# A change to a kernel

A Trainium2 kernel in Tile for eight cores. Each change is traced through the code before it is run; then its result is given, and at the end why.

## The inputs

From the reference program:

~~~python
D_MODEL = 2048
BATCH = 1
SEQ = 512
DEPTH = 1
HEAD_DIM = 64
N_HEADS_A = 16
N_HEADS_B = 16
N_KV_B = 2
REP_B = N_HEADS_B // N_KV_B
D_A = N_HEADS_A * HEAD_DIM
D_B = N_HEADS_B * HEAD_DIM
D_KV_B = N_KV_B * HEAD_DIM
D_MIX = D_A + D_B
IN_COLS = 3 * D_A + D_B + 2 * D_KV_B
N_ALIBI = N_HEADS_A + N_HEADS_B
DILATED_CFG = ((128, 1), (512, 4), (2048, 16))
SWA_WINDOW = 128
BLK = 128
D_FF = -(-(8 * D_MODEL) // (3 * 256)) * 256
EPS = 1e-6
kernel_name = "hybrid_dilated_swa_sink_alibi"
_drawn_inputs = setup_float32
def setup_float32(seed: int = 0) -> dict:
    key = jax.random.key(0)
    ks = jax.random.split(key, 12)
    f32 = jnp.float32
    x = jax.random.normal(ks[0], (BATCH, SEQ, D_MODEL), f32)
    attn_norm = 1.0 + 0.05 * jax.random.normal(ks[1], (DEPTH, D_MODEL), f32)
    w_in = jax.random.normal(ks[2], (DEPTH, D_MODEL, IN_COLS), f32) * D_MODEL ** -0.5
    sinks = 0.5 * jax.random.normal(ks[3], (DEPTH, N_HEADS_B), f32)
    out_norm_a = 1.0 + 0.05 * jax.random.normal(ks[4], (DEPTH, D_A), f32)
    out_norm_b = 1.0 + 0.05 * jax.random.normal(ks[5], (DEPTH, D_B), f32)
    w_out = jax.random.normal(ks[6], (DEPTH, D_MIX, D_MODEL), f32) * D_MIX ** -0.5
    ffn_norm = 1.0 + 0.05 * jax.random.normal(ks[7], (DEPTH, D_MODEL), f32)
    w_gate = jax.random.normal(ks[8], (DEPTH, D_MODEL, D_FF), f32) * D_MODEL ** -0.5
    w_up = jax.random.normal(ks[9], (DEPTH, D_MODEL, D_FF), f32) * D_MODEL ** -0.5
    w_down = jax.random.normal(ks[10], (DEPTH, D_FF, D_MODEL), f32) * D_FF ** -0.5
    final_norm = 1.0 + 0.05 * jax.random.normal(ks[11], (D_MODEL,), f32)
    return {"x": x, "attn_norm": attn_norm, "w_in": w_in, "sinks": sinks,
            "out_norm_a": out_norm_a, "out_norm_b": out_norm_b, "w_out": w_out,
            "ffn_norm": ffn_norm, "w_gate": w_gate, "w_up": w_up, "w_down": w_down,
            "final_norm": final_norm}
def setup_float32(seed=0):
    import zlib
    import numpy as np
    out = dict(_drawn_inputs(seed))
    spreads = {}
    factors = {}
    for name, (base, spread) in spreads.items():
        noise = np.random.default_rng([zlib.crc32(name.encode()), seed]).standard_normal(out[name].shape)
        drawn = base * np.exp(spread * noise) if base else spread * noise
        out[name] = __import__('jax').numpy.asarray(drawn.astype(out[name].dtype))
    for name, factor in factors.items():
        out[name] = (out[name] * factor).astype(out[name].dtype)
    return out
def setup_inputs():
    return {k: jnp.asarray(v).astype(jnp.bfloat16) for k, v in setup_float32(0).items()}
~~~

## The kernel

This version passes the check below. Parts that the changes do not touch are left out, as marked.

~~~python
import contextlib
import numpy as np
from concourse import mybir
import concourse.bass as bass
from concourse.masks import make_identity
ALL = ("core_a", "core_b", "hbm")
BF = mybir.dt.bfloat16
F32 = mybir.dt.float32
ACT = mybir.ActivationFunctionType
ALU = mybir.AluOpType
AX = mybir.AxisListType
ET = mybir.EngineType
EPS = 1e-6
NEG = -1e30
D = 2048
# ... lines 16 to 27 left out
def tables():
# ... lines 29 to 31 left out
    mult = ((dist <= 128).astype(np.float64) + (dist % 4 == 0) + (dist % 16 == 0)) * (dist >= 0)
    lnm = np.where(mult > 0, np.log(np.maximum(mult, 1e-9)), NEG).astype(np.float32)
# ... lines 34 to 37 left out
    return lnm, np.broadcast_to(sl[:, None, :], (8, 128, 4)).astype(np.float32).copy()
def weave(dense, light):
    n, m = len(dense), len(light)
    i = 0
    for j, f in enumerate(light):
        f()
        upto = (j + 1) * n // m
        while i < upto:
            dense[i]()
            i += 1
    while i < n:
        dense[i]()
        i += 1
def kernel(tc, ins, outs):
    nc = tc.nc
    G = [list(range(8))]
    x = ins["x"][0]
    w_in = ins["w_in"][0]
    out = outs[0][0]
    lnm_np, sl_np = tables()
    lnm_d = nc.inline_tensor(lnm_np, name="lnm")
    sl_d = nc.inline_tensor(sl_np, name="slopes")
    def after(later, earlier):
# ... lines 61 to 67 stand in the diff
        attn = attn_cm.__enter__()
        psum = st.enter_context(tc.psum_pool(name="ps", bufs=1))
        early_cm = tc.sbuf_pool(name="early", bufs=1)
        early = early_cm.__enter__()
        nbufs = {"mm": 3, "S": 2, "PT": 2, "po": 1}
        def bank(tag, shape, dt=F32):
            return psum.tile(shape, dt, tag=tag, name=tag, bufs=nbufs[tag])
        GX = pool.tile([128, 8, 1040], BF, name="GX")
        GK = pool.tile([128, 8, 192], BF, name="GK")
# ... lines 77 to 87 stand in the diff
            sem = sems.pop(0)
            inc = cc.remote_dma_broadcast_einops(dst.bitcast(F32), src.bitcast(F32), remote_sem=sem, repeat=pattern,
                                                 sizes=sizes)
# ... lines 91 to 120 stand in the diff
            nc.sync.dma_start(out=wkv[:, 8 * kc:8 * kc + 8, :], in_=wv[:, 8 * kc:8 * kc + 8, 4096:4352])
# ... lines 122 to 137 stand in the diff
                    d = nc.sync.dma_start(out=w[:, 8 * q:8 * q + 8, :],
# ... lines 139 to 144 stand in the diff
        make_identity(nc, idf[:])
        onf = pool.tile([128, 128], F32, name="onf")
        nc.vector.memset(onf[:], 1.0)
        onb = pool.tile([128, 1], BF, name="onb")
        nc.vector.memset(onb[:], 1.0)
        mhalf = pool.tile([128, 4], F32, name="mhalf")
        nc.vector.memset(mhalf[:], -0.5)
        gc = pool.tile([128, 20], F32, name="gc")
        def rstd_from(dst, src, n):
            w = int(np.prod(dst.shape[1:]))
            nc.gpsimd.tensor_scalar(out=dst, in0=src, scalar1=1.0 / n, scalar2=EPS, op0=ALU.mult, op1=ALU.add)
            nc.gpsimd.tensor_tensor(out=dst, in0=dst, in1=mhalf[:, 0:w], op=ALU.pow)
        def bc_rows(dst, rstd, n):
            ps = bank("S", [128, 128 * n])
            for t in range(n):
                dg = rot.tile([128, 128], F32, name="dg")
                nc.vector.tensor_scalar(out=dg[:], in0=idf[:], scalar1=rstd[:, t:t + 1], scalar2=None, op0=ALU.mult)
                nc.tensor.matmul(ps[:, t * 128:(t + 1) * 128], onf[:], dg[:], start=True, stop=True)
            nc.scalar.copy(out=dst, in_=ps[:])
        nc.gpsimd.iota(dist, pattern=[[-1, 512]], base=384, channel_multiplier=1,
                       allow_small_or_imprecise_dtypes=True)
# ... lines 166 to 174 stand in the diff
                                        op0=ALU.mult)
                nc.gpsimd.affine_select(out=mB[h][:], in_=mB[h][:], compare_op=ALU.is_ge, fill=NEG, base=128,
# ... lines 177 to 183 stand in the diff
        qTb, kTb = [attn.tile([128, 512], BF, name=n) for n in ("qTb", "kTb")]
        vB = attn.tile([128, 256], BF, name="vB")
        acc = {}
        def x_tr(kc, hf):
            def f():
                tp = bank("PT", [128, 4, 256], BF)
                for k in range(4):
                    for t in range(2):
                        nc.tensor.transpose(tp[:, k, t * 128:(t + 1) * 128],
                                            xs[:, 2 * hf + t, (4 * kc + k) * 128:(4 * kc + k + 1) * 128], idb[:])
# ... lines 194 to 214 stand in the diff
                    acc["qk"], acc["v"] = bank("mm", [128, 2, 256]), bank("mm", [128, 2, 128])
                qk, v = acc["qk"], acc["v"]
                for k in range(4 * kc, 4 * kc + 4):
                    r = xT[:, k, 256 * hf:256 * hf + 256]
                    nc.tensor.matmul(qk[:, 0, :], wA[0][:, k, :], r, start=k == 0, stop=k == 15, skip_group_check=True)
                    nc.tensor.matmul(qk[:, 1, :], wA[1][:, k, :], r, start=False, stop=k == 15, skip_group_check=True)
                    for t in range(2):
                        nc.tensor.matmul(v[:, t, :], xT[:, k, 256 * hf + t * 128:256 * hf + (t + 1) * 128],
                                         wA[2][:, k, :], start=(k == 0 and t == 0), stop=k == 15,
# ... lines 224 to 230 stand in the diff
                    for t in range(2):
                        nc.scalar.mul(vA[:, 256 * hf + t * 128:256 * hf + (t + 1) * 128], v[:, t, :],
                                      rstd1[:, 2 * hf + t:2 * hf + t + 1])
            return f
        wkk = early.tile([128, 16, 2, 64], BF, name="wkk")
        wvv = early.tile([128, 16, 64], BF, name="wvv")
        xTo = early.tile([128, 16, 128], BF, name="xTo")
        skv = attn.tile([128, 192], BF, name="skv")
        def kv_prep():
            gpid = nc.gpsimd.partition_id()
            grp = gpid // 4
            tl = gpid % 4
            for kc in range(2):
                ks = slice(8 * kc, 8 * kc + 8)
                for dup in range(2):
                    nc.gpsimd.tensor_copy(out=wkk[:, ks, dup, :], in_=wkv[:, ks, bass.ds(grp * 64, 64)])
                nc.gpsimd.tensor_copy(out=wvv[:, ks, :], in_=wkv[:, ks, bass.ds(grp * 64 + 128, 64)])
                nc.gpsimd.tensor_copy(out=xTo[:, ks, :], in_=xT[:, ks, bass.ds(tl * 128, 128)])
        def kv_mm():
            ps = bank("mm", [128, 192])
            for k in range(16):
                nc.tensor.matmul(ps[:, 0:128], wkk[:, k, :, :].rearrange("p a b -> p (a b)"), xTo[:, k, :],
                                 start=k == 0, stop=k == 15, skip_group_check=True)
                nc.tensor.matmul(ps[:, 128:192], xTo[:, k, :], wvv[:, k, :], start=False, stop=k == 15,
                                 skip_group_check=True)
            nc.vector.tensor_copy(out=skv[:], in_=ps[:])
            bcast(GK[:], skv[:], "R p f -> S p R f")
        def kv_take():
            grp = nc.vector.partition_id() // 4
            nc.vector.tensor_tensor(out=kTb[:].rearrange("p (t f) -> p t f", t=4), in0=GK[:, bass.ds(grp * 4, 4), 0:128],
                                    in1=r1bc[:].rearrange("p (t f) -> p t f", t=4), op=ALU.mult)
            nc.vector.tensor_tensor(out=vB[:].rearrange("p (t f) -> p t f", t=4), in0=GK[:, bass.ds(grp * 4, 4), 128:192],
                                    in1=rstd1[:].unsqueeze(2).to_broadcast([128, 4, 64]), op=ALU.mult)
        def q_b(c, hf):
            def f():
                if c == 0:
                    acc["qb"] = bank("mm", [128, 256])
                for k in range(8 * c, 8 * c + 8):
                    nc.tensor.matmul(acc["qb"][:], wA[3][:, k, :], xT[:, k, 256 * hf:256 * hf + 256], start=k == 0,
                                     stop=k == 15)
                if c == 1:
                    hs = slice(256 * hf, 256 * hf + 256)
                    nc.vector.scalar_tensor_tensor(out=qTb[:, hs], in0=acc["qb"][:], scalar=0.125, in1=r1bc[:, hs],
                                                   op0=ALU.mult, op1=ALU.mult)
            return f
        trig = {}
        def attention(is_a, hf):
            q, k, v = (qT, kT, vA) if is_a else (qTb, kTb, vB)
            go, gcol = (0, 16) if is_a else (520, 17)
            st8 = {}
            def s1(t):
                def f():
# ... lines 283 to 312 stand in the diff
                    k0, nb, nk, Ps = st8[t]
                    pt = bank("PT", [128, 2, nk], BF)
                    for h in range(2):
                        for b in range(nb):
                            nc.tensor.transpose(pt[:, h, b * 128:(b + 1) * 128], Ps[h][:, b * 128:(b + 1) * 128], idb[:])
                    pts = attn.tile([128, 2, 512], BF, name="pts", bufs=2)
                    nc.vector.tensor_copy(out=pts[:, 0, 0:nk], in_=pt[:, 0, :])
                    nc.scalar.copy(out=pts[:, 1, 0:nk], in_=pt[:, 1, :])
                    st8[t] = (k0, nb, pts)
                return f
            def s3(t):
                def f():
                    k0, nb, pts = st8[t]
                    if t % 2 == 0:
                        st8["sq"] = attn.tile([128, 256], BF, name="sq", bufs=2)
                        st8["sd"] = attn.tile([128, 2, 130], BF, name="sd", bufs=4)
                    sq, sd = st8["sq"], st8["sd"]
                    po = bank("po", [128, 128])
                    for h in range(2):
                        hp = slice(64 * h, 64 * h + 64)
                        for b in range(nb):
                            kb = k0 + b
                            vv = (v[:, kb * 128 + 64 * h:kb * 128 + 64 * h + 64] if is_a
                                  else v[:, kb * 64:kb * 64 + 64])
                            nc.tensor.matmul(po[hp, :], vv, pts[:, h, b * 128:(b + 1) * 128], start=b == 0,
                                             stop=b == nb - 1)
                    i = t % 2
                    nc.scalar.activation(out=sq[:, 128 * i:128 * i + 128], in_=po[:], func=ACT.Square)
                    nc.vector.tensor_scalar(out=sd[:, i, 0:128], in0=po[:], scalar1=gc[:, gcol:gcol + 1], scalar2=None,
                                            op0=ALU.mult)
                return f
            def s4():
                sq, sd = st8["sq"], st8["sd"]
                pq = bank("S", [128, 2])
                for i in range(2):
                    nc.tensor.matmul(pq[:, i:i + 1], sq[:, 128 * i:128 * i + 128], onb[:], start=True, stop=True)
                nc.scalar.copy(out=sd[:, :, 128:130].bitcast(F32).rearrange("p t o -> p (t o)"), in_=pq[:])
# ... lines 350 to 358 stand in the diff
                def f():
                    if i == 0:
                        st8[t] = bank("mm", [128, 2, 256])
                    for r in range(8):
                        o = 520 * i + 130 * t
# ... lines 364 to 402 stand in the diff
            for t in (2 * hf, 2 * hf + 1):
                nc.vector.reduce_sum(out=rstd2[:, t:t + 1],
                                     in_=G2[:, :, t, 256:258].bitcast(F32).rearrange("p r o -> p (r o)"), axis=AX.X)
            ts = slice(2 * hf, 2 * hf + 2)
            rstd_from(rstd2[:, ts], rstd2[:, ts], D)
            bc_rows(r2bc[:, hf, :], rstd2[:, ts], 2)
        def up(j, hf, lp, wr):
            st8 = {}
            def rhs(k):
                return G2[:, k // 2, 2 * hf:2 * hf + 2, (k % 2) * 128:(k % 2) * 128 + 128]
            def mm(i, k0):
                def f():
                    if i == 0 and k0 == 0:
                        st8["p"] = bank("mm", [128, 2, 256] if j < 5 else [128, 1, 256])
                    w = wr if j == 5 else wgu[("w_gate", "w_up")[i], j // 2]
                    for k in range(k0, k0 + 8):
                        lw = w[:, k, :] if j == 5 else w[:, k, (j % 2) * 128:(j % 2) * 128 + 128]
                        nc.tensor.matmul(st8["p"][:, i, :].rearrange("p (t f) -> p t f", t=2), lw, rhs(k),
                                         start=k == 0, stop=k == 15)
                return f
            def fin():
                p = st8["p"]
                n = 128 if j < 5 else 64
                sl = lp.tile([128, 256], BF, name="sl")
                ac = lp.tile([128, 256], BF, name="ac", bufs=3)
                hs = slice(256 * hf, 256 * hf + 256)
# ... lines 429 to 443 left out
                else:
                    bcast(AR[:, :, hs], ac[0:64], "R (a b) f -> S (R a) b f", {"a": 16, "b": 4})
            ps = [mm(0, 0), mm(0, 8)] + ([mm(1, 0), mm(1, 8)] if j < 5 else [])
            last = ps.pop()
            return ps + [lambda: (last(), fin())]
        s3 = pool.tile([128, 4, 258], BF, name="s3")
        rf = pool.tile([128, 4], F32, name="rf")
        def down(t, lp, wd):
            pd = bank("mm", [128, 256])
            ts = slice(t * 128, (t + 1) * 128)
            for j in range(5):
                for r in range(8):
                    nc.tensor.matmul(pd[:], AC[:, j, r, ts], wd[:, j, r, :], start=(j == 0 and r == 0), stop=False)
            for b in range(4):
                nc.tensor.matmul(pd[:], AR[:, b, ts], wd[:, 5, b, :], start=False, stop=b == 3)
            x2 = lp.tile([128, 256], F32, name="x2")
            nc.vector.tensor_tensor(out=x2[:], in0=pd[:], in1=x1[:, t, :], op=ALU.add)
            junk = rot.tile([128, 1024], BF, name="junk", bufs=2)
            nc.scalar.activation(out=junk[:, 0:256], in_=x2[:], func=ACT.Square, accum_out=s3[:, t, 256:258].bitcast(F32))
            nc.vector.tensor_tensor(out=s3[:, t, 0:256], in0=x2[:], in1=gf[:], op=ALU.mult)
            bcast(GX[:, :, 258 * t:258 * t + 258], s3[:, t, :], "R p f -> S p R f")
        def finish(t, lp):
            nc.vector.reduce_sum(out=rf[:, t:t + 1],
                                 in_=GX[:, :, 258 * t + 256:258 * t + 258].bitcast(F32).rearrange("p r o -> p (r o)"),
                                 axis=AX.X)
            rstd_from(rf[:, t:t + 1], rf[:, t:t + 1], D)
            ot = lp.tile([128, 8, 256], BF, name="ot")
# ... lines 471 to 541 stand in the diff
~~~

## The check

Each version is built for the chip and then run in the instruction-level simulator with its race detector on. The run must end, and the outputs must be finite and agree with the reference within bounds. A version can fail by a data race, a semaphore race, a deadlock, NaN or inf, wrong values, a read of memory that it has not written, or a refusal by the build. The simulator fills memory that was never written with NaN and refuses most reads of bytes that still belong to an earlier tile. Tile gives a tile its slot at its first write; tiles of one tag take their slots in the order in which the code first writes them, while other ready work may be reordered; a deadlock over slots is found when the kernel is built.

## Change 1, to the kernel above

~~~diff
--- before.py
+++ after.py
@@ -61,7 +61,7 @@
         tc.add_manual_dep(later.ins, earlier.ins.name,
                           mybir.DependencyInfo(mybir.DependencyClass.Sync, mybir.DependencyReason.DATA), reason="order")
     with contextlib.ExitStack() as st:
-        st.enter_context(tc.manual_schedule(engines={ET.PE}))
+        st.enter_context(tc.manual_schedule(engines={ET.PE, ET.DVE, ET.Activation, ET.Pool, ET.SP}))
         pool = st.enter_context(tc.sbuf_pool(name="sb", bufs=1))
         rot = st.enter_context(tc.sbuf_pool(name="rot", bufs=3))
         attn_cm = tc.sbuf_pool(name="attn", bufs=1, side="right")
@@ -77,11 +77,14 @@
         G2 = pool.tile([128, 8, 4, 258], BF, name="G2")
         AC = pool.tile([128, 5, 8, 512], BF, name="AC")
         AR = pool.tile([128, 4, 512], BF, name="AR")
-        flat = AC[:].rearrange("p j r f -> p (j r f)")
-        xs = flat[:, 0:8192].rearrange("p (t d) -> p t d", t=4)
-        xT = flat[:, 8192:16384].rearrange("p (k s) -> p k s", k=16)
+        wd = pool.tile([128, 6, 8, 256], BF, name="wd")
+        wdf = wd[:].rearrange("p j r f -> p (j r f)")
+        xs = wdf[:, 0:8192].rearrange("p (t d) -> p t d", t=4)
+        wkv = wdf[:, 8192:12288].rearrange("p (k c) -> p k c", k=16)
+        xT = AC[:].rearrange("p j r f -> p (j r f)")[:, 0:8192].rearrange("p (k s) -> p k s", k=16)
+        g2f = G2[:].rearrange("p r t f -> p (r t f)")
         cc = st.enter_context(
-            tc.collective(replica_groups=G, shared_outs=[t[:] for t in (GX, GK, G2, AC, AR)], sems=23)
+            tc.collective(replica_groups=G, shared_outs=[t[:] for t in (GX, GK, G2, AC, AR)], sems=25)
         )
         sems = list(cc.sems)
         def bcast(dst, src, pattern, sizes=None):
@@ -91,30 +94,37 @@
             trig = cc.last_trigger
             cc.wait_inc(sem, inc, acquire=[dst])
             return trig
-        pid = nc.sync.partition_id()
         xv = x.rearrange("(t p) d -> p t d", p=128)
-        wA = [early.tile([128, 16, 128], BF, name=f"wA{i}") for i in range(4)]
-        wkv = flat[:, 16384:20480].rearrange("p (k c) -> p k c", k=16)
+        wA = [g2f[:, 2048 * i:2048 * i + 2048].rearrange("p (k c) -> p k c", k=16) for i in range(3)]
+        wA.append(early.tile([128, 16, 128], BF, name="wqb")[:])
         wv = w_in.rearrange("(k p) c -> p k c", p=128)
         gains = early.tile([20, 128], BF, name="gains")
         aux = AR[:].rearrange("p b f -> p (b f)").bitcast(F32)
         lnm, dist = aux[:, 0:512], aux[:, 512:1024]
         slc = pool.tile([128, 4], F32, name="slc")
         snk = pool.tile([128, 2], BF, name="snk")
-        for kc in range(4):
+        def ld_x0(kc):
             nc.sync.dma_start(out=xs[:, 0:2, kc * 512:(kc + 1) * 512], in_=xv[:, 0:2, kc * 512:(kc + 1) * 512])
-            if kc == 0:
-                nc.scalar.dma_start(out=gains[0:16, :], in_=ins["attn_norm"][0].rearrange("(k p) -> k p", p=128))
-                nc.scalar.dma_start(out=gains[16:17, :], in_=ins["out_norm_a"][:, :])
-                nc.scalar.dma_start(out=gains[17:18, :], in_=ins["out_norm_b"][:, :])
-                nc.scalar.dma_start(out=gains[18:20, :], in_=ins["ffn_norm"][0].rearrange("(k p) -> k p", p=128))
+        def ld_wa(kc):
             for i in range(3):
                 nc.sync.dma_start(out=wA[i][:, 4 * kc:4 * kc + 4, :],
                                   in_=wv[:, 4 * kc:4 * kc + 4, bass.ds(pid * 128 + 1024 * i, 128)])
-            if kc == 1:
-                nc.sync.dma_start(out=lnm, in_=lnm_d[:, :])
-                nc.sync.dma_start(out=slc[:], in_=sl_d[bass.ds(pid, 1), :, :].rearrange("o p f -> (o p) f"))
-                nc.sync.dma_start(out=snk[:], in_=ins["sinks"][:, :].to_broadcast([128, 2]))
+        ld_x0(0)
+        nc.scalar.dma_start(out=gains[0:16, :], in_=ins["attn_norm"][0].rearrange("(k p) -> k p", p=128))
+        nc.scalar.dma_start(out=gains[16:17, :], in_=ins["out_norm_a"][:, :])
+        nc.scalar.dma_start(out=gains[17:18, :], in_=ins["out_norm_b"][:, :])
+        nc.scalar.dma_start(out=gains[18:20, :], in_=ins["ffn_norm"][0].rearrange("(k p) -> k p", p=128))
+        pid = nc.sync.partition_id()
+        ld_wa(0)
+        ld_x0(1)
+        ld_wa(1)
+        ld_x0(2)
+        ld_x0(3)
+        ld_wa(2)
+        ld_wa(3)
+        nc.sync.dma_start(out=lnm, in_=lnm_d[:, :])
+        nc.sync.dma_start(out=slc[:], in_=sl_d[bass.ds(pid, 1), :, :].rearrange("o p f -> (o p) f"))
+        nc.sync.dma_start(out=snk[:], in_=ins["sinks"][:, :].to_broadcast([128, 2]))
         for kc in range(2):
             nc.sync.dma_start(out=xs[:, 2:4, kc * 1024:(kc + 1) * 1024], in_=xv[:, 2:4, kc * 1024:(kc + 1) * 1024])
         for kc in range(2):
@@ -122,16 +132,19 @@
         for kc in range(2):
             nc.sync.dma_start(out=wA[3][:, 8 * kc:8 * kc + 8, :],
                               in_=wv[:, 8 * kc:8 * kc + 8, bass.ds(pid * 128 + 3072, 128)])
+        wo = pool.tile([128, 16, 256], BF, name="wo")
         xo = pool.tile([128, 4, 256], BF, name="xo")
-        nc.sync.dma_start(out=xo[:], in_=xv[:, :, bass.ds(pid * 256, 256)])
-        wo = pool.tile([128, 16, 256], BF, name="wo")
-        nc.sync.dma_start(out=wo[:], in_=ins["w_out"][0].rearrange("(k p) c -> p k c", p=128))
         gf = pool.tile([128, 256], BF, name="gf")
-        nc.sync.dma_start(out=gf[:], in_=ins["final_norm"][:].rearrange("(o c) -> o c", o=1).to_broadcast([128, 256]))
+        def ld_wo():
+            for q in range(2):
+                nc.sync.dma_start(out=wo[:, 8 * q:8 * q + 8, :],
+                                  in_=ins["w_out"][0].rearrange("(k p) c -> p k c", p=128)[:, 8 * q:8 * q + 8, :])
+            nc.sync.dma_start(out=xo[:], in_=xv[:, :, bass.ds(pid * 256, 256)])
+            nc.sync.dma_start(out=gf[:], in_=ins["final_norm"][:].rearrange("(o c) -> o c", o=1).to_broadcast([128, 256]))
         wgu = {}
-        def load_up_block(b, p, gate=None):
+        def load_up_block(b, p, gate, names=("w_gate", "w_up")):
             lo, hi = 256 * b, min(704, 256 * b + 256)
-            for n in ("w_gate", "w_up"):
+            for n in names:
                 w = p.tile([128, 16, hi - lo], BF, name=f"{n}{b}", bufs=1)
                 wgu[n, b] = w
                 for q in range(2):
@@ -139,6 +152,8 @@
                                           in_=ins[n][0].rearrange("(k p) c -> p k c", p=128)[:, 8 * q:8 * q + 8, lo:hi])
                     if gate is not None:
                         after(d, gate)
+        warm = pool.tile([128, 512], BF, name="warm")
+        nc.vector.memset(warm[:], 0.5)
         idb = pool.tile([128, 128], BF, name="idb")
         make_identity(nc, idb[:])
         idf = pool.tile([128, 128], F32, name="idf")
@@ -166,9 +181,14 @@
         mA = [attn.tile([128, 512], F32, name=f"mA{h}") for h in range(2)]
         mB = [attn.tile([128, 256], F32, name=f"mB{h}") for h in range(2)]
         nsk = pool.tile([128, 2], F32, name="nsk")
+        LB0 = [attn.tile([128, 129], F32, name=f"LB0{h}") for h in range(2)]
+        LB = [[attn.tile([128, 257], F32, name=f"LB{h}{i}") for i in range(2)] for h in range(2)]
         def biases():
             nc.vector.tensor_scalar(out=nsk[:], in0=snk[:], scalar1=-1.0, scalar2=None, op0=ALU.mult)
             for h in range(2):
+                nc.vector.tensor_copy(out=LB0[h][:, 128:129], in_=nsk[:, h:h + 1])
+                for i in range(2):
+                    nc.vector.tensor_copy(out=LB[h][i][:, 256:257], in_=nsk[:, h:h + 1])
                 nc.vector.scalar_tensor_tensor(out=mA[h][:], in0=dist, scalar=slc[:, h:h + 1], in1=lnm,
                                                op0=ALU.mult, op1=ALU.add)
                 nc.gpsimd.tensor_scalar(out=mB[h][:], in0=dist[:, 256:512], scalar1=slc[:, 2 + h:3 + h], scalar2=None,
@@ -177,7 +197,7 @@
                                         pattern=[[-1, 256]], channel_multiplier=1)
                 nc.gpsimd.affine_select(out=mB[h][:], in_=mB[h][:], compare_op=ALU.is_ge, fill=NEG, base=-1,
                                         pattern=[[1, 256]], channel_multiplier=-1)
-        ssq = pool.tile([128, 4, 2], F32, name="ssq")
+        ssq = pool.tile([128, 4, 4], F32, name="ssq")
         rstd1 = pool.tile([128, 4], F32, name="rstd1")
         r1bc = attn.tile([128, 512], F32, name="r1bc")
         qT, kT, vA = [attn.tile([128, 512], BF, name=n) for n in ("qTa", "kTa", "vA")]
@@ -194,21 +214,24 @@
                 for k in range(4):
                     kk = 4 * kc + k
                     o = xT[:, kk, 256 * hf:256 * hf + 256]
-                    if k % 2 == 0 or hf == 1:
+                    if k < 2 or (hf == 1 and k == 2):
                         nc.vector.tensor_scalar(out=o, in0=tp[:, k, :], scalar1=gc[:, kk:kk + 1], scalar2=None,
                                                 op0=ALU.mult)
                     else:
                         nc.scalar.mul(o, tp[:, k, :], gc[:, kk:kk + 1])
-                if kc % 2 == 1:
-                    for t in range(2):
-                        junk = rot.tile([128, 1024], BF, name="junk", bufs=2)
-                        nc.scalar.activation(out=junk[:], in_=xs[:, 2 * hf + t, (kc - 1) * 512:(kc + 1) * 512],
-                                             func=ACT.Square, accum_out=ssq[:, 2 * hf + t, kc // 2:kc // 2 + 1])
-                if kc == 3:
-                    ts = slice(2 * hf, 2 * hf + 2)
-                    nc.vector.reduce_sum(out=rstd1[:, ts], in_=ssq[:, ts, :], axis=AX.X)
-                    rstd_from(rstd1[:, ts], rstd1[:, ts], D)
             return f
+        def x_sq(hf, kc, n):
+            for t in range(2):
+                junk = rot.tile([128, 1024], BF, name="junk", bufs=2)
+                nc.scalar.activation(out=junk[:, 0:512 * n], in_=xs[:, 2 * hf + t, kc * 512:(kc + n) * 512],
+                                     func=ACT.Square, accum_out=ssq[:, 2 * hf + t, kc:kc + 1])
+        def x_rstd(hf):
+            ts = slice(2 * hf, 2 * hf + 2)
+            if hf == 0:
+                nc.vector.reduce_sum(out=rstd1[:, ts], in_=ssq[:, ts, :], axis=AX.X)
+            else:
+                nc.vector.reduce_sum(out=rstd1[:, ts], in_=ssq[:, ts, 0:3:2], axis=AX.X)
+            rstd_from(rstd1[:, ts], rstd1[:, ts], D)
         def qkv_a(kc, hf):
             def f():
                 if kc == 0:
@@ -224,7 +247,6 @@
                                          skip_group_check=True)
                 if kc == 3:
                     hs = slice(256 * hf, 256 * hf + 256)
-                    bc_rows(r1bc[:, hs], rstd1[:, 2 * hf:2 * hf + 2], 2)
                     nc.vector.scalar_tensor_tensor(out=qT[:, hs], in0=qk[:, 0, :], scalar=0.125, in1=r1bc[:, hs],
                                                    op0=ALU.mult, op1=ALU.mult)
                     nc.vector.tensor_tensor(out=kT[:, hs], in0=qk[:, 1, :], in1=r1bc[:, hs], op=ALU.mult)
@@ -283,30 +305,42 @@
                     k0 = 0 if is_a else max(0, t - 1)
                     nb = t + 1 - k0
                     nk = nb * 128
-                    st8[t] = (k0, nb, nk, [])
+                    nm = rot.tile([128, 2], F32, name="nm", bufs=4)
+                    ss = rot.tile([128, 2], F32, name="ss", bufs=4)
+                    sps, Ls, Ps = [], [], []
                     for h in range(2):
                         hp = slice(64 * h, 64 * h + 64)
                         sp = bank("S", [128, 512])
                         nc.tensor.matmul(sp[:, 0:nk], q[hp, t * 128:(t + 1) * 128], k[hp, k0 * 128:k0 * 128 + nk],
                                          start=True, stop=True)
-                        L = attn.tile([128, 513], F32, name="L", bufs=4)
-                        nm = rot.tile([128, 1], F32, name="nm", bufs=8)
-                        ss = rot.tile([128, 1], F32, name="ss", bufs=8)
+                        sps.append(sp)
+                    for h in range(2):
                         if is_a:
+                            L = attn.tile([128, 512], F32, name="L", bufs=4)
                             bias, init, ne = mA[h][:, 512 - nk:512], 3e38, nk
                         else:
+                            L = LB0[h] if t == 0 else LB[h][t % 2]
                             bias, init, ne = mB[h][:, 256 - nk:256], nsk[:, h:h + 1], nk + 1
-                            nc.gpsimd.tensor_copy(out=L[:, nk:nk + 1], in_=nsk[:, h:h + 1])
-                        nc.vector.tensor_tensor_reduce(out=L[:, 0:nk], in0=sp[:, 0:nk], in1=bias, scale=-1.0,
-                                                       scalar=init, op0=ALU.add, op1=ALU.min, accum_out=nm[:])
+                        nc.vector.tensor_tensor_reduce(out=L[:, 0:nk], in0=sps[h][:, 0:nk], in1=bias, scale=-1.0,
+                                                       scalar=init, op0=ALU.add, op1=ALU.min,
+                                                       accum_out=nm[:, h:h + 1])
                         P = attn.tile([128, 513], BF, name="P", bufs=4)
-                        nc.scalar.activation(out=P[:, 0:ne], in_=L[:, 0:ne], func=ACT.Exp, bias=nm[:], scale=-1.0,
-                                             accum_out=ss[:])
-                        nc.vector.reciprocal(out=ss[:], in_=ss[:])
+                        nc.scalar.activation(out=P[:, 0:ne], in_=L[:, 0:ne], func=ACT.Exp, bias=nm[:, h:h + 1],
+                                             scale=-1.0, accum_out=ss[:, h:h + 1])
+                        Ps.append(P)
+                    st8[t] = (k0, nb, nk, Ps, ss)
+                return f
+            def s1b(t):
+                def f():
+                    k0, nb, nk, Ps, ss = st8[t]
+                    nc.vector.reciprocal(out=ss[:], in_=ss[:])
+                    Pns = []
+                    for h in range(2):
                         Pn = attn.tile([128, 512], BF, name="Pn", bufs=4)
-                        nc.vector.tensor_scalar(out=Pn[:, 0:nk], in0=P[:, 0:nk], scalar1=ss[:], scalar2=None,
-                                                op0=ALU.mult)
-                        st8[t][3].append(Pn)
+                        nc.vector.tensor_scalar(out=Pn[:, 0:nk], in0=Ps[h][:, 0:nk], scalar1=ss[:, h:h + 1],
+                                                scalar2=None, op0=ALU.mult)
+                        Pns.append(Pn)
+                    st8[t] = (k0, nb, nk, Pns)
                 return f
             def s2(t):
                 def f():
@@ -350,9 +384,9 @@
                 gw = GX[:, :, go + 260 * hf:go + 260 * hf + 260]
                 trig[is_a, hf] = bcast(gw, sd[:].rearrange("p t f -> p (t f)"), "R p f -> S p R f")
             a, b = 2 * hf, 2 * hf + 1
-            return [s1(a), s1(b), s2(a), s3(a), s2(b), s3(b), s4]
+            return [s1(a), s1b(a), s1(b), s2(a), s1b(b), s3(a), s2(b), s3(b), s4]
         x1 = pool.tile([128, 4, 256], F32, name="x1")
-        rab = pool.tile([128, 4, 2], F32, name="rab")
+        rab = pool.tile([128, 2, 4], F32, name="rab")
         def w_out(hf):
             st8 = {}
             def part(t, i):
@@ -364,39 +398,43 @@
                         nc.tensor.matmul(st8[t][:, i, :], GX[:, r, o:o + 128], wo[:, 8 * i + r, :], start=r == 0,
                                          stop=r == 7)
                 return f
+            def stats(i):
+                def f():
+                    for t in (2 * hf, 2 * hf + 1):
+                        o = 520 * i + 130 * t + 128
+                        nc.vector.reduce_sum(out=rab[:, i, t:t + 1],
+                                             in_=GX[:, :, o:o + 2].bitcast(F32).rearrange("p r o -> p (r o)"), axis=AX.X)
+                    ts = slice(2 * hf, 2 * hf + 2)
+                    rstd_from(rab[:, i, ts], rab[:, i, ts], 1024)
+                return f
+            def fin_a(t):
+                def f():
+                    nc.vector.scalar_tensor_tensor(out=x1[:, t, :], in0=st8[t][:, 0, :], scalar=rab[:, 0, t:t + 1],
+                                                   in1=xo[:, t, :], op0=ALU.mult, op1=ALU.add)
+                return f
             def fin(t):
                 def f():
-                    for i in range(2):
-                        o = 520 * i + 130 * t + 128
-                        nc.vector.reduce_sum(out=rab[:, t, i:i + 1],
-                                             in_=GX[:, :, o:o + 2].bitcast(F32).rearrange("p r o -> p (r o)"), axis=AX.X)
-                    rstd_from(rab[:, t, :], rab[:, t, :], 1024)
-                    if t % 2 == 0:
-                        st8["s2"] = rot.tile([128, 2, 258], BF, name="s2", bufs=2)
-                    s2 = st8["s2"]
+                    s2 = rot.tile([128, 258], BF, name="s2", bufs=2)
                     pw = st8[t]
-                    nc.vector.scalar_tensor_tensor(out=x1[:, t, :], in0=pw[:, 0, :], scalar=rab[:, t, 0:1],
-                                                   in1=xo[:, t, :], op0=ALU.mult, op1=ALU.add)
                     x1b = rot.tile([128, 256], BF, name="x1b", bufs=2)
-                    nc.vector.scalar_tensor_tensor(out=x1b[:], in0=pw[:, 1, :], scalar=rab[:, t, 1:2], in1=x1[:, t, :],
-                                                   op0=ALU.mult, op1=ALU.add)
-                    nc.vector.scalar_tensor_tensor(out=x1[:, t, :], in0=pw[:, 1, :], scalar=rab[:, t, 1:2],
+                    nc.vector.scalar_tensor_tensor(out=x1b[:], in0=pw[:, 1, :], scalar=rab[:, 1, t:t + 1],
                                                    in1=x1[:, t, :], op0=ALU.mult, op1=ALU.add)
                     junk = rot.tile([128, 1024], BF, name="junk", bufs=2)
-                    nc.scalar.activation(out=junk[:, 0:256], in_=x1[:, t, :], func=ACT.Square,
-                                         accum_out=s2[:, t % 2, 256:258].bitcast(F32))
+                    nc.scalar.activation(out=junk[:, 0:256], in_=x1b[:], func=ACT.Square,
+                                         accum_out=s2[:, 256:258].bitcast(F32))
                     tp = bank("PT", [128, 256], BF)
                     for c in range(2):
                         nc.tensor.transpose(tp[:, c * 128:(c + 1) * 128], x1b[:, c * 128:(c + 1) * 128], idb[:])
-                    nc.vector.tensor_scalar(out=s2[:, t % 2, 0:128], in0=tp[:, 0:128], scalar1=gc[:, 18:19],
+                    nc.vector.tensor_scalar(out=s2[:, 0:128], in0=tp[:, 0:128], scalar1=gc[:, 18:19],
                                             scalar2=None, op0=ALU.mult)
-                    nc.scalar.mul(s2[:, t % 2, 128:256], tp[:, 128:256], gc[:, 19:20])
-                    if t % 2 == 1:
-                        gw = G2[:, :, t - 1:t + 1, :].rearrange("p r t f -> p r (t f)")
-                        trig["x1", hf] = bcast(gw, s2[:].rearrange("p t f -> p (t f)"), "R p f -> S p R f")
+                    nc.scalar.mul(s2[:, 128:256], tp[:, 128:256], gc[:, 19:20])
+                    trig["x1", t] = bcast(G2[:, :, t, :], s2[:], "R p f -> S p R f")
+                    nc.vector.scalar_tensor_tensor(out=x1[:, t, :], in0=pw[:, 1, :], scalar=rab[:, 1, t:t + 1],
+                                                   in1=x1[:, t, :], op0=ALU.mult, op1=ALU.add)
                 return f
             a, b = 2 * hf, 2 * hf + 1
-            return [part(a, 0), part(b, 0)], [part(a, 1), part(b, 1), fin(a), fin(b)]
+            return {"A": [part(a, 0), part(b, 0)], "SA": stats(0), "FA": [fin_a(a), fin_a(b)], "SB": stats(1),
+                    "B": [part(a, 1), part(b, 1)], "F": [fin(a), fin(b)]}
         rstd2 = pool.tile([128, 4], F32, name="rstd2")
         r2bc = pool.tile([128, 2, 256], F32, name="r2bc")
         def up_stats(hf):
@@ -471,71 +509,151 @@
             nc.vector.tensor_scalar(out=ot[:], in0=GX[:, :, 258 * t:258 * t + 256], scalar1=rf[:, t:t + 1],
                                     scalar2=None, op0=ALU.mult)
             nc.sync.dma_start(out=out[t * 128:(t + 1) * 128, :], in_=ot[:].rearrange("p r c -> p (r c)"))
+        def dummy(n):
+            def f():
+                ps = bank("po", [128, 512])
+                for _ in range(n):
+                    nc.tensor.matmul(ps[:], warm[:, 0:128], warm[:], start=True, stop=True)
+            return f
+        dummy(6)()
         gps = bank("S", [128, 20], BF)
         nc.tensor.transpose(gps[:], gains[:], idb[0:20, 0:20])
         nc.vector.tensor_copy(out=gc[:], in_=gps[:])
         x_tr(0, 0)()
-        for kc in range(4):
-            if kc < 3:
-                x_tr(kc + 1, 0)()
-            qkv_a(kc, 0)()
-            if kc == 1:
-                biases()
-        dense = [x_tr(0, 1), x_tr(1, 1), qkv_a(0, 1), x_tr(2, 1), qkv_a(1, 1), x_tr(3, 1), qkv_a(2, 1), qkv_a(3, 1)]
-        weave(dense, attention(True, 0))
+        x_sq(0, 0, 1)
+        dummy(4)()
+        x_tr(1, 0)()
+        qkv_a(0, 0)()
+        x_sq(0, 1, 1)
+        dummy(4)()
+        x_tr(2, 0)()
+        qkv_a(1, 0)()
+        x_sq(0, 2, 1)
+        dummy(4)()
+        x_tr(3, 0)()
+        x_sq(0, 3, 1)
+        x_rstd(0)
+        bc_rows(r1bc[:, 0:256], rstd1[:, 0:2], 2)
+        qkv_a(2, 0)()
+        dummy(4)()
+        qkv_a(3, 0)()
+        biases()
+        A0 = attention(True, 0)
+        A0[0]()
+        x_sq(1, 0, 2)
+        x_tr(0, 1)()
+        A0[1]()
+        x_tr(1, 1)()
+        A0[2]()
+        qkv_a(0, 1)()
+        x_sq(1, 2, 2)
+        x_rstd(1)
+        A0[3]()
+        x_tr(2, 1)()
+        A0[4]()
+        qkv_a(1, 1)()
+        A0[5]()
+        A0[6]()
+        x_tr(3, 1)()
+        bc_rows(r1bc[:, 256:512], rstd1[:, 2:4], 2)
+        A0[7]()
+        qkv_a(2, 1)()
+        A0[8]()
+        load_up_block(0, pool, trig[True, 0], ("w_gate",))
         kv_prep()
+        qkv_a(3, 1)()
+        kv_mm()
+        ld_wo()
+        A1 = attention(True, 1)
+        A1[0]()
         q_b(0, 0)()
-        kv_mm()
+        A1[1]()
         q_b(1, 0)()
-        load_up_block(0, pool, trig[True, 0])
-        aA1 = attention(True, 1)
-        aB0 = attention(False, 0)
+        A1[2]()
+        q_b(0, 1)()
+        A1[3]()
+        q_b(1, 1)()
+        A1[4]()
         kv_take()
-        weave([q_b(0, 1), q_b(1, 1)], aA1[0:3] + aB0[0:2])
+        B0 = attention(False, 0)
+        A1[5]()
+        B0[0]()
+        A1[6]()
+        B0[1]()
+        B0[2]()
+        A1[7]()
+        B0[3]()
+        B0[4]()
+        A1[8]()
+        B0[5]()
+        load_up_block(0, pool, trig[True, 1], ("w_up",))
         early_cm.__exit__(None, None, None)
         late = st.enter_context(tc.sbuf_pool(name="late", bufs=1, reuse_waits="tile"))
-        for f in (aA1[3], aB0[2], aA1[4], aB0[3], aA1[5], aB0[4], aA1[6], aB0[5], aB0[6]):
-            f()
-        aB1 = attention(False, 1)
-        wa0, wb0 = w_out(0)
-        weave(wa0, aB1[0:3])
-        load_up_block(1, pool, trig[False, 0])
-        weave(wb0[0:2], aB1[3:7])
-        wb0[2]()
-        wb0[3]()
+        w0, w1 = w_out(0), w_out(1)
+        w0["SA"]()
+        B0[6]()
+        w0["A"][0]()
+        B0[7]()
+        w0["A"][1]()
+        B0[8]()
+        load_up_block(1, late, trig[False, 0])
+        B1 = attention(False, 1)
+        w0["FA"][0]()
+        w0["FA"][1]()
+        B1[0]()
+        w1["SA"]()
+        w1["A"][0]()
+        B1[1]()
+        B1[2]()
+        w1["A"][1]()
+        B1[3]()
+        B1[4]()
+        B1[5]()
+        w0["SB"]()
+        w0["B"][0]()
+        w0["F"][0]()
+        w0["B"][1]()
+        w0["F"][1]()
+        B1[6]()
+        B1[7]()
+        B1[8]()
         attn_cm.__exit__(None, None, None)
         lp = st.enter_context(tc.sbuf_pool(name="lp", bufs=2, side="right", reuse_waits="tile"))
-        load_up_block(2, lp, trig["x1", 0])
+        load_up_block(2, lp, trig["x1", 1])
         wr = lp.tile([128, 16, 128], BF, name="wr", bufs=1)
+        w1["FA"][0]()
+        w1["FA"][1]()
+        dummy(8)()
+        up_stats(0)
+        for f in up(0, 0, lp, wr):
+            f()
+        w1["SB"]()
+        for f in w1["B"]:
+            f()
+        u1 = up(1, 0, lp, wr)
+        w1["F"][0]()
+        u1[0]()
+        w1["F"][1]()
+        for f in u1[1:]:
+            f()
         nc.gpsimd.tensor_copy(out=wr[:, :, 0:64], in_=wgu["w_gate", 2][:, :, 128:192])
         nc.gpsimd.tensor_copy(out=wr[:, :, 64:128], in_=wgu["w_up", 2][:, :, 128:192])
-        wa1, wb1 = w_out(1)
-        for f in wa1:
-            f()
-        up_stats(0)
-        for f in up(0, 0, lp, wr) + wb1[0:2] + up(1, 0, lp, wr)[0:0]:
-            f()
-        u1 = up(1, 0, lp, wr)
-        u1[0]()
-        wb1[2]()
-        wb1[3]()
-        for f in u1[1:]:
-            f()
-        wd = late.tile([128, 6, 8, 256], BF, name="wd")
         wdv = ins["w_down"][0].rearrange("(r f) c -> r f c", r=8)
+        for r in range(8):
+            d = nc.sync.dma_start(out=wd[:, 0:5, r, :], in_=wdv[r, 0:640, :].rearrange("(j p) c -> p j c", p=128))
+            after(d, trig["x1", 3])
+        for r in range(8):
+            d = nc.sync.dma_start(out=wd[16 * r:16 * r + 16, 5, 0:4, :],
+                                  in_=wdv[r, 640:704, :].rearrange("(a b) c -> a b c", b=4))
         for j in range(2, 6):
             for f in up(j, 0, lp, wr):
                 f()
-        for r in range(8):
-            d = nc.sync.dma_start(out=wd[:, 0:5, r, :], in_=wdv[r, 0:640, :].rearrange("(j p) c -> p j c", p=128))
-            after(d, trig["x1", 1])
-        for r in range(8):
-            d = nc.sync.dma_start(out=wd[16 * r:16 * r + 16, 5, 0:4, :],
-                                  in_=wdv[r, 640:704, :].rearrange("(a b) c -> a b c", b=4))
         up_stats(1)
         for j in range(6):
             for f in up(j, 1, lp, wr):
                 f()
         for t in range(4):
             down(t, lp, wd)
-            finish(t, lp)
+            if t > 0:
+                finish(t - 1, lp)
+        finish(3, lp)
~~~

### Trace

1. Hunks in order.
- `manual_schedule` goes from `{ET.PE}` to PE, DVE, Activation, Pool and SP.
- `wd` moves into `pool`; `xs` and `wkv` become views of `wd`, `xT` stays in `AC`, `wA[0..2]` become views of `G2`; `sems` goes 23 to 25.
- Loads are reordered into `ld_x0`, `ld_wa`, `ld_wo`; `load_up_block` gets `names`; `warm` is added.
- `LB0` and `LB` are added with sink columns; `ssq` is [128,4,4]; `x_sq` and `x_rstd` are split off; `bc_rows` moves to the caller.
- `attention` splits `s1` into `s1` and `s1b`, with `S` tiles for both heads at once.
- `w_out` returns pieces A, SA, FA, SB, B, F; there is one `G2` broadcast per t; `rab` is transposed.
- `dummy` uses tag `po`; the main sequence is rewritten; block 1 goes to `late`.

2. Semaphores. `bcast` pops one per call: kv 1, attention 4, x1 4 (one per t), up 12, down 4. The sum is 25, equal to `sems=25`. Before, x1 took 2 and the sum was 23. No pop from an empty list.

3. Views. `g2f` has 8·4·258 = 8256 columns and `wA[2]` ends at 6144. `wdf` has 6·8·256 = 12288; `xs` ends at 8192 and `wkv` at 12288. Can a peer's x1 broadcast overwrite `wA` in `G2` while this core still reads it? A peer's `fin(0)` needs this core's B0 message. This core's B0 transposes follow `qkv_a(3, 1)`, the last reader of `wA[0..2]`, on PE. The Trainium skill's TensorE page has matmuls starting and completing in program order, so the message follows those reads. `xT` in `AC` is likewise last read by `q_b(1, 1)` and by `kv_prep`, both ahead of this core's B0 message. Closed.

4. Late `wd` load. Its writes overlap `xs` and `wkv`, but these are views of the same tile, so the readers are tracked. `down` reads `wd[:, j]` for j < 5 and `wd[:, 5, b]` for b < 4; both are loaded. Closed.

5. Space, per partition, with 32-byte rounding. `pool`: GX 16640, GK 3072, G2 16512, AC 40960, AR 4096, wd 24576, wo 8192, xo 2048, gf 512, block 0 16384, warm 1024, idb 256, idf 512, onf 512, x1 4096, r2bc 2048, s3 2080, and small tiles 448: 143968. `rot`: dg 1536, junk 4096, nm and ss 256, s2 1088, x1b 1024: 8000. `attn`: mA 4096, mB 2048, LB0 1088, LB 4224, r1bc 2048, the A q/k/v 3072, qTb and kTb 2048, vB 512, skv 384, L 8192, P 4224, Pn 4096, pts 4096, sq 1024, sd 2176: 43328. `early` holds 14592 and `late` 16384, never both. The peak is 143968 + 8000 + 43328 + 16384 = 211680. The Trainium skill's SBUF page leaves 224 − 16, about 208 KiB. It fits by about 1,200 bytes.

6. Statistics. For hf 0, `x_sq(0, kc, 1)` writes `ssq` columns 0 to 3 and all four are summed. For hf 1, `x_sq(1, 0, 2)` and `x_sq(1, 2, 2)` write columns 0 and 2, and `ssq[:, ts, 0:3:2]` reads exactly those. Closed.

7. Sink columns. For B, t = 0 has nk = 128 and reads column 128 of `LB0`; t = 1 to 3 have nk = 256 and read column 256 of `LB[h][t % 2]`. `biases()` writes both before the first B step, and each `tensor_tensor_reduce` writes only 0:nk. Closed.

8. Attention rings. Is any slot asked for before its old tile's last reader? With A1 and B0 interleaved: `Pn` 0,1 at A1[1], read at A1[3], reused at B0[1]; `Pn` 2,3 at A1[4], read at A1[6], reused at B0[4]. `pts` is written at A1[3], A1[6], B0[3], B0[6]; the first two are read at A1[5] and A1[7], before their reuse. `sd` has four tiles in four slots. `S`: two per `s1`, both read within it. `PT` and `po` are drained close to their writes; the `dummy` tiles have no reader. Closed.

9. Ring `mm`, with `"mm": 3`, a line outside the diff. Early part: `qk` and `v` for hf 0 are drained at `qkv_a(3, 0)`, the next two at `qkv_a(3, 1)`, then kv and two `qb`, each drained in turn. All are free when `w_out` starts.

10. The `w_out` use of `mm`. `part(t, i)` has `if i == 0:` then `st8[t] = bank("mm", [128, 2, 256])`, and for i = 1 it writes the other half of that same tile. Each tile therefore lives from A through FA and B to `fin(t)`, which reads `pw[:, 1, :]` last. Trips in the new sequence:
- `w0["A"][0]()`: tile for t = 0, one slot held.
- `w0["A"][1]()`: tile for t = 1, two held.
- `w0["FA"]` reads half 0 only; neither tile is finished.
- `w1["A"][0]()`: tile for t = 2, three held.
- `w1["A"][1]()`: tile for t = 3, a fourth, with no slot free.

11. Could a slot come free before that fourth first write? The tile of t = 0 still has `w0["B"][0]()`, which writes `st8[0][:, 1, :]`, and `w0["F"][0]()`; both come after `w1["A"][1]()`, with B1[3] to B1[5] and `w0["SB"]` between. t = 1 waits for `w0["B"][1]` and `w0["F"][1]`, later still. t = 2 waits for `w1["B"]`, far later.

12. Could PE run `w0["B"][0]` first? PE is under `manual_schedule`, before and after the change, so its order is the code's order. The matmuls of `w1["A"][1]` wait for a slot; the `w0["B"][0]` matmuls that lead to freeing one stand behind them on the same engine. Even without that order, slots of a tag go in order of first write and only t = 0 to 2 hold them. The cycle needs no data and no timing. The old sequence held only `wa0`'s two tiles until `wb0[3]` and took `wa1` afterwards, so it never asked for a fourth.

13. Remaining places, briefly. `trig["x1", 1]` and `trig["x1", 3]` are set before they are used as gates. `load_up_block` has gates for both halves of block 0. Later `up` tiles use one `mm` at a time beside two `w1` tiles, which fits three. Engine legality: the new Pool and DVE operands stay off Pool–PSUM.

14. Weighing. The space total is tight but fits, and cross-core reuse of `G2` is ordered through the B0 message. The one certain fault is the fourth `mm` tile in `w1["A"][1]()`, which waits on tiles whose last accesses lie behind it on PE. The forecast is a slot deadlock, found when the kernel is built.

Verdict before the run: it deadlocks (chance of passing: 4 in 100).

### Result

The version deadlocked.

~~~text
concourse.bass_interp.DeadlockException: Deadlock detected!
Tile LB00_185 (needed by I-389, InstTensorCopy from kernel.py::191) is waiting for a slot of tag 'LB00' (without tag= or offset=, a tile's tag is its name) of pool 'attn' (bufs=1); all of that tag's slots are held by LB00_183.
Tile S_461 (needed by I-462, InstMatmult from kernel.py::314) is waiting for a slot of tag 'S' (without tag= or offset=, a tile's tag is its name) of pool 'ps' (bufs=2); all of that tag's slots are held by S_412, S_414.
If the tiles on a line above must be live at the same time, raise bufs= for their tag or give some of them another tag.
Core 0, ins I-390, InstTensorCopy from kernel.py::191 deadlocked waiting for instruction I-389, InstTensorCopy from kernel.py::191 to start in instruction I-390
Core 0, ins I-391, InstTensorScalarPtr from kernel.py::192 deadlocked waiting for instruction I-390, InstTensorCopy from kernel.py::191 to start in instruction I-391
Core 0, ins I-399, InstTensorCopy from kernel.py::189 deadlocked waiting for instruction I-391, InstTensorScalarPtr from kernel.py::192 to start in instruction I-399
Core 0, ins I-399, InstTensorCopy from kernel.py::189 deadlocked waiting for instruction I-390, InstTensorCopy from kernel.py::191 to start in instruction I-399
Core 0, ins I-400, InstTensorCopy from kernel.py::191 deadlocked waiting for instruction I-399, InstTensorCopy from kernel.py::189 to start in instruction I-400
Core 0, ins I-401, InstTensorCopy from kernel.py::191 deadlocked waiting for instruction I-400, InstTensorCopy from kernel.py::191 to start in instruction I-401
Core 0, ins I-402, InstTensorScalarPtr from kernel.py::192 deadlocked waiting for instruction I-401, InstTensorCopy from kernel.py::191 to start in instruction I-402
Core 0, ins I-417, InstCustomDveAnt from kernel.py::324 deadlocked waiting for instruction I-391, InstTensorScalarPtr from kernel.py::192 to complete in instruction I-417
[cut]
~~~

## Trying a fix

The message says LB00_185 waits for tag LB00, held by LB00_183. No trace step found this. LB0 names its tiles LB00 and LB01; LB forms the same names for h=0, i=0 and 1. A tile's tag is its name, so two pairs share single slots. Line 191's sink copy into LB[0][0] cannot start while attention still needs LB0[0]; later DVE work queues behind it. S_461 is then likely a consequence: S_412 and S_414 await blocked DVE reads. The printed message is cut. The repair chosen is distinct names, since both tiles must live together as `biases()` writes them. Steps 10 to 12 found a separate fault, hidden here: w1["A"][1] asks for a fourth mm tile. Eight PSUM banks are already allotted, so moving that piece after w0["F"][0] is the cure.

~~~diff
--- before.py
+++ after.py
@@ -182,5 +182,5 @@
         mB = [attn.tile([128, 256], F32, name=f"mB{h}") for h in range(2)]
         nsk = pool.tile([128, 2], F32, name="nsk")
-        LB0 = [attn.tile([128, 129], F32, name=f"LB0{h}") for h in range(2)]
+        LB0 = [attn.tile([128, 129], F32, name=f"LZ{h}") for h in range(2)]
         LB = [[attn.tile([128, 257], F32, name=f"LB{h}{i}") for i in range(2)] for h in range(2)]
         def biases():
@@ -606,5 +606,4 @@
         B1[1]()
         B1[2]()
-        w1["A"][1]()
         B1[3]()
         B1[4]()
@@ -614,4 +613,5 @@
         w0["F"][0]()
         w0["B"][1]()
+        w1["A"][1]()
         w0["F"][1]()
         B1[6]()
~~~

LZ0 and LZ1 get their own slots, so every sink copy can start. The fourth mm tile is now first written after w0["F"][0] has issued the last read of t = 0, leaving t = 1, 2, 3 in three slots; later up tiles find one free beside t = 2 and 3. Distinct names cost 1088 bytes, already counted in the trace's 211680 of about 212,800. The remaining risk is a fault in the large rewrite that this build stop hid. Chance of passing: 77 in 100.

The patched version passed the check.

The pass confirms that the three edits together remove the reported collision and leave no fault the check sees; the patched version was not run on a chip. It does not show which edits were needed: no run reached the `mm` shortage or tested the move alone. The patch cures the fault and keeps the change, giving up only the place of `w1["A"][1]` among the B1 pieces. Renaming the `LB` list would serve as well.

## Why change 1 failed

The rule that decides the case is in the message: without `tag=` or `offset=` a tile's tag is its name, and `attn` has `bufs=1`. Before the change `mA`, `mB` and the other names in `attn` differed, and the sink column was a part of the `L` tile, written in `s1` for B; no `LB` list existed. The last users of `LB0[0]` are in `B0[0]`, whose `tensor_tensor_reduce` stands behind I-389 on DVE. The change also puts DVE under `manual_schedule`, so that step cannot go first and free the slot.

The `mm` shortage follows a second rule: a slot comes free only after its tile's last access, and PE keeps the code's order. The old sequence protected it by finishing both tiles of `w_out(0)` before it took those of `w_out(1)`.

On a chip. The build stops while the instructions are being ordered, so no program exists and nothing reaches a chip.

The trace in hindsight. It reached the outcome by a cause other than the one reported. Steps 10 to 12 decided it, on a fourth `mm` tile; the message names `LB00`, met far earlier in `biases()`.

Step 7 is false: "`biases()` writes both before the first B step". I-389, a copy into `LB[0][0]`, never starts.

Step 5 is false for this version: "LB0 1088". The two names share the larger `LB00` and `LB01` slots, so it adds 0; `attn` is 42240 and the peak 210592. The patched version does have the 1088 and the peak of 211680, and it fits.

Step 12 overreaches with "Even without that order": `w0["B"]` writes tiles that already hold slots, so it is the PE order that keeps it from running first and freeing one.

Step 14 is false: "The one certain fault"; the shared tag is another.

The `mm` count itself holds in the code: four tiles for three slots. No run reached it. The patched version lacks that fault, since `w1["A"][1]` now comes after `w0["F"][0]`. As far as the simulator goes, its pass also speaks for `sems=25` and the `G2` views, which the patch leaves alone.

To carry over. When a change adds lists of tiles named by f-strings in one pool, expand every name for every index and look for equal ones: without `tag=` or `offset=`, equal names share a tag, and with `bufs=1` the second tile waits for the first one's last reader. It is a deadlock where that reader stands behind the second tile's first write in an order that is kept, as on an engine under `manual_schedule`.
